# A change to a kernel

A Trainium2 kernel in raw Bass for eight cores. Each change is traced through the code before it is run; then its result is given, and at the end why.

## The inputs

From the reference program:

~~~python
D_MODEL = 1024
BATCH = 1
SEQ = 512
DEPTH = 1
MLA_HEADS = 8
MLA_NOPE = 64
MLA_ROPE = 32
MLA_V = 64
Q_LORA = 384
KV_LORA = 256
ROPE_THETA = 10000.0
MLA_QK = MLA_NOPE + MLA_ROPE
MLA_WIDTH = MLA_HEADS * MLA_V
DIL_HEADS = 8
DIL_HEAD_DIM = 64
DIL_PATTERNS = ((128, 1), (512, 4), (2048, 16))
DIL_WIDTH = DIL_HEADS * DIL_HEAD_DIM
BLOCK = 128
N_BRANCH = 2
D_FF = 4 * D_MODEL
LN_EPS = 1e-5
RMS_EPS = 1e-6
NEG = -1e30
ALPHA = (2 * DEPTH) ** 0.25
BETA = (8 * DEPTH) ** -0.25
SPLITS = (Q_LORA,
          Q_LORA + KV_LORA,
          Q_LORA + KV_LORA + MLA_ROPE,
          Q_LORA + KV_LORA + MLA_ROPE + 3 * DIL_WIDTH)
IN_WIDTH = Q_LORA + KV_LORA + MLA_ROPE + 3 * DIL_WIDTH + N_BRANCH * D_MODEL
kernel_name = 'hybrid_mla_dilated_gated_deepnorm'
_drawn_inputs = setup_inputs
def setup_inputs(seed: int = 0) -> dict:
    key = jax.random.key(seed)
    ks = jax.random.split(key, 20)
    f32 = jnp.float32
    def nrm(k, shape, fan_in, scale=1.0):
        return jax.random.normal(k, shape, f32) * (fan_in ** -0.5) * scale
    def gain(k, shape):
        return 1.0 + 0.02 * jax.random.normal(k, shape, f32)
    def small(k, shape):
        return 0.02 * jax.random.normal(k, shape, f32)
    L_ = DEPTH
    return {
        'x': jax.random.normal(ks[0], (BATCH, SEQ, D_MODEL), f32),
        'w_in': nrm(ks[1], (L_, D_MODEL, IN_WIDTH), D_MODEL),
        'b_gate': small(ks[2], (L_, N_BRANCH, D_MODEL)),
        'g_q_a': gain(ks[3], (L_, Q_LORA)),
        'w_uq': nrm(ks[4], (L_, Q_LORA, MLA_HEADS * MLA_QK), Q_LORA),
        'g_kv_a': gain(ks[5], (L_, KV_LORA)),
        'w_ukv': nrm(ks[6], (L_, KV_LORA, MLA_HEADS * (MLA_NOPE + MLA_V)), KV_LORA),
        'w_o_mla': nrm(ks[7], (L_, MLA_WIDTH, D_MODEL), MLA_WIDTH, BETA),
        'w_o_dil': nrm(ks[8], (L_, DIL_WIDTH, D_MODEL), DIL_WIDTH, BETA),
        'w_out': nrm(ks[9], (L_, D_MODEL, D_MODEL), D_MODEL, BETA),
        'ln1_g': gain(ks[10], (L_, D_MODEL)),
        'ln1_b': small(ks[11], (L_, D_MODEL)),
        'w_ff1': nrm(ks[12], (L_, D_MODEL, D_FF), D_MODEL, BETA),
        'w_ff2': nrm(ks[13], (L_, D_FF, D_MODEL), D_FF, BETA),
        'ln2_g': gain(ks[14], (L_, D_MODEL)),
        'ln2_b': small(ks[15], (L_, D_MODEL)),
    }
def setup_inputs(seed=0):
    import zlib
    import numpy as np
    out = dict(_drawn_inputs(seed))
    spreads = {}
    factors = {'b_gate': 8.0,
     'g_q_a': 8.0,
     'w_uq': 2.756,
     'g_kv_a': 8.0,
     'ln1_g': 8.055,
     'ln1_b': 7.835,
     'ln2_g': 8.24,
     'ln2_b': 8.232}
    for name, (base, spread) in spreads.items():
        noise = np.random.default_rng([zlib.crc32(name.encode()), seed]).standard_normal(out[name].shape)
        drawn = base * np.exp(spread * noise) if base else spread * noise
        out[name] = __import__('jax').numpy.asarray(drawn.astype(out[name].dtype))
    for name, factor in factors.items():
        out[name] = (out[name] * factor).astype(out[name].dtype)
    return out
~~~

## The kernel

This version passes the check below. Parts that the changes do not touch are left out, as marked.

~~~python
from contextlib import ExitStack
import numpy as np
import concourse.bass as bass
from concourse import mybir
F32 = mybir.dt.float32
F32R = mybir.dt.float32r
ALU = mybir.AluOpType
ACT = mybir.ActivationFunctionType
AX = mybir.AxisListType
P = 128
D, S, DFF = 1024, 512, 4096
NCORES = 8
OWN = S // NCORES
RANGE = 2 * OWN
KD, KF = D // P, DFF // P
NT = S // P
DKEYS = 384
ND = DKEYS // P
HEADS, NOPE, ROPE, VD = 8, 64, 32, 64
QK, HALF = NOPE + ROPE, ROPE // 2
PAIRS = HEADS // 2
QL, KVL = 384, 256
NQL, NKVL = QL // P, KVL // P
KVR = KVL + ROPE
DW = HEADS * 64
# ... lines 26 to 28 left out
NEG = -1e30
ALPHA = 2.0 ** 0.25
MLA_SCALE, DIL_SCALE = QK ** -0.5, 64 ** -0.5
SLOPES = [2.0 ** (-8.0 * (i + 1) / HEADS) for i in range(HEADS)]
PATTERNS = ((128, 1), (512, 4), (2048, 16))
FB = 1024
NFB = DFF // FB
FT = FB // P
WIDTHS = [("ident", P), ("fold", OWN), ("average", P), ("difference", P), ("dist", DKEYS), ("count", DKEYS), ("slope", PAIRS),
          ("cos_k", NT * HALF), ("sin_k", NT * HALF), ("cos_q", HALF), ("sin_q", HALF)]
AT, _at = {}, 0
# ... lines 40 to 44 left out
COL_GQ, COL_GKV, COL_BG = 0, NQL, NQL + NKVL
# ... lines 46 to 58 left out
""".split()]
UNITS = ([("lora", k) for k in range(KD)] + [("dv", i) for i in range(KD // 2)] + [("dqk", k) for k in range(KD - 2)]
         + [("uq", k) for k in range(NQL)] + [("dqk", k) for k in range(KD - 2, KD)] + [u for u in MIDDLE if u[0] in ("z", "ukv", "o")]
# ... lines 62 to 80 stand in the diff
ORDER += _units("lora", 0, KD) + [("lora_end", 0)]
ORDER += _units("dv", 0, 1) + [("lora_norm", 0)] + _units("dv", 1, KD // 2) + [("dv_end", 0)]
ORDER += _units("dqk", 0, 2) + [("kv_t", 0)] + _units("dqk", 2, 4) + [("qa_t", 0)] + _units("dqk", 4, 6)
ORDER += _units("uq", 0, NQL) + [("uq_end", 0)] + _units("dqk", 6, KD) + [("dqk_end", 0)]
ORDER += [("unit", UN[_u]) if _u in UN else _u for _u in MIDDLE] + _units("out", 0, KD) + [("norm", 0), ("norm_end", 0)]
for _b in range(NFB):
    ORDER += _units("ff1", _b * KD, _b * KD + 4)
    if _b:
        ORDER += [("hidden", _b - 1)]
# ... lines 90 to 120 stand in the diff
    own = list(range(base + parity, base + RANGE, 2))
    near = [t for t in range(base - RANGE, base + RANGE) if t >= 0 and t not in own]
    far = [t for t in range(0, max(base - RANGE, 0)) if t % 2 == parity]
    first = own + near + far
    assert len(first) <= DKEYS
    return np.array(first + [t for t in range(S) if t not in first])
def constants(core):
# ... lines 128 to 130 left out
    t[:, AT["fold"]] = np.tile(np.eye(OWN), (2, 1))
    rows = np.tile(order[:OWN], 2)[:, None]
# ... lines 133 to 145 left out
    own = np.tile(ang[:OWN], (2, 1))
# ... lines 147 to 149 left out
def causal_mask(core):
    order = tokens_of(core)
    return np.where(order[None, :] <= np.tile(order[:OWN], 2)[:, None], 0.0, NEG).astype(np.float32)
def layer_kernel(nc, a, out):
    st, early = ExitStack(), ExitStack()
    with st:
        def sb(name, shape, dt=F32, stack=st):
            return stack.enter_context(nc.sbuf_tensor(name, shape, dt))
# ... lines 158 to 166 stand in the diff
        cst_l = sb("constants", [P, LASTING])
        identr = sb("identity_rounded", [P, P], F32R)
# ... lines 169 to 174 stand in the diff
        qat = sb("q_a_t", [P, NQL, 2, OWN], F32R, early)
        vd = sb("dil_values", [P, ND, 2, DW], F32R, early)
# ... lines 177 to 181 left out
        qr3 = sb("q_rotary_t", [3 * ROPE, HEADS * OWN], F32R, early)
        qbm = sb("mla_queries_t", [P, PAIRS, 2, P], F32R, early)
# ... lines 184 to 211 stand in the diff
            return cst_l[:, at] if at.stop <= LASTING else cst_a[:, at.start - LASTING:at.stop - LASTING]
        ident, fold = const("ident"), const("fold")
# ... lines 214 to 229 left out
        raw_in = [sem(f"raw_in{n}") for n in range(NRAW + NLATE)]
        cst_in, cols_in, rows_in, mask_in = sem("cst_in"), sem("cols_in"), [sem(f"rows_in{n}") for n in range(2)], sem("mask_in")
        w_high, w_high_vector, w_low, w_low_pool, unit_done = (sem(n) for n in ("w_high", "w_high_vector", "w_low", "w_low_pool", "unit_done"))
        eps_set, zero_set = sem("eps_set"), sem("zero_set")
        qa_half, qa_sum, qa_sq, qa_dev, qa_normed = sem("qa_half"), sem("qa_sum"), sem("qa_sq"), sem("qa_dev"), sem("qa_normed")
        kv_read, kv_dev, kv_normed, k_rot = sem("kv_read"), sem("kv_dev"), sem("kv_normed"), sem("k_rot")
        dv_high, dv_low, dq_read, dk_high, dk_low = sem("dv_high"), sem("dv_low"), sem("dq_read"), sem("dk_high"), sem("dk_low")
        kvt_ps, kvt_high, kvt_low = sem("kvt_ps"), sem("kvt_high"), sem("kvt_low")
        qat_ps, qat_high, qat_low = sem("qat_ps"), sem("qat_high"), sem("qat_low")
        uq_read, q_rot, dqt_ps, dqt_high, dqt_low = sem("uq_read"), sem("q_rot"), sem("dqt_ps"), sem("dqt_high"), sem("dqt_low")
        qt_ps, qt_high, qt_low = sem("qt_ps"), sem("qt_high"), sem("qt_low")
# ... lines 241 to 253 stand in the diff
        def load(u):
            kind, n = u
            rows = slice(n * P, (n + 1) * P)
# ... lines 257 to 270 left out
                j = n % PAIRS
                return [(0, a[("w_o_dil", "w_o_mla")[n // PAIRS]][0][j * P:(j + 1) * P, :])]
# ... lines 273 to 289 stand in the diff
            RAW_COUNT[u] = _count[SLOT[n]]
        def raw_place(u):
# ... lines 292 to 298 stand in the diff
        def parts(u):
            src = raw_place(u)
# ... lines 301 to 315 stand in the diff
                    sp.wait_ge(pv_ps, PAIRS)
                elif SLOT[n] - NRAW in AFTER_LAST:
                    sp.wait_ge(sc_ps, 2 * PAIRS)
                for first, src in load(u):
                    sp.dma_start(raw_place(u)[:, first:first + src.shape[1]], src).then_inc(raw_in[SLOT[n]], 16)
                if n == SLOT.index(NRAW + AFTER_VALUES.start):
                    sp.wait_ge(pv_ps, PAIRS)
# ... lines 323 to 329 stand in the diff
                    sp.dma_start(cst_a[:, :], a["const"][:, LASTING:CONST_W]).then_inc(cst_in, 16)
                    sp.dma_start(cols[:, :], a["cols"]).then_inc(cols_in, 16)
            sp.wait_ge(rows_set, 2)
            sp.dma_start(out[:, 0:S], rows[0:OWN, 1, :]).then_inc(out_done, 16)
            sp.wait_ge(out_done, 32)
        @block.gpsimd
# ... lines 336 to 344 stand in the diff
            for q in (qbd, qbm):
                nc.gpsimd.memset(q[:, :, :, :].rearrange("p j s n -> p (j s n)").bitcast(F32), 0.0).then_inc(zero_set, 1)
            pool.dma_start(maskr[:, :], a["mask"]).then_inc(mask_in, 16)
            pool.dma_start(identr[:, :], a["const"][:, AT["ident"]]).then_inc(mask_in, 16)
            def dilated_bias(j):
# ... lines 350 to 354 left out
                nc.gpsimd.tensor_scalar(bias[:, j % 2, :], const("dist"), const("slope")[:, j:j + 1], None, ALU.mult).then_inc(pchain, 1)
                pool.wait_ge(pchain, j + 1)
                nc.gpsimd.tensor_tensor(bias[:, j % 2, :], bias[:, j % 2, :], const("count"), ALU.add).then_inc(bias_set, 1)
            def residual():
                pool.wait_ge(rows_in[0], 16 * 5)
# ... lines 360 to 366 stand in the diff
                elif kind == "max" and n + 2 < PAIRS:
# ... lines 368 to 371 left out
        def _(act):
            copy = ACT.Copy
# ... lines 374 to 381 stand in the diff
                ins.then_inc(w_high, 1)
            def done(kind, n):
                act.wait_ge(unit_done, UN[(kind, n)] + 1)
# ... lines 385 to 449 left out
            def exp(g):
# ... lines 451 to 454 left out
                src, factor = (prob[:, n, 0:w], 1.0) if g < PAIRS else (bank[n][:, :], MLA_SCALE)
                nc.scalar.activation(prob[:, n, 0:w], src, ACT.Exp, bias=nm[:, n:n + 1], scale=factor,
                                     accum_out=rs[:, n:n + 1]).then_inc(exp_set, 1)
            def p_split(g):
                w = DKEYS if g < PAIRS else S
                act.wait_ge(pt_ps, g + 1)
                if g >= 2:
                    act.wait_ge(pv_ps, g - 1)
                nc.scalar.activation(pt(g)[:, 0, 0:w], bank[2 + g % 2][:, 0:w], copy).then_inc(pt_high, 1)
            def pv_out(g):
# ... lines 465 to 496 stand in the diff
            def ff1_end(b):
# ... lines 498 to 515 stand in the diff
                    lora_norm()
# ... lines 517 to 538 left out
                elif kind == "pv_out":
                    pv_out(n)
                elif kind == "z_end":
# ... lines 542 to 549 stand in the diff
                    ff1_end(n)
                elif kind == "hidden":
                    hidden(n)
        @block.vector
        def _(dve):
            links = [0]
            def link(ins):
                links[0] += 1
                ins.then_inc(dchain, 1)
                dve.wait_ge(dchain, links[0])
            def low(dst, src, high, signal):
                nc.vector.tensor_tensor(dst, src, high.bitcast(F32), ALU.subtract).then_inc(signal, 1)
            def prep(u):
# ... lines 563 to 572 stand in the diff
                low(lo[:, cl:], src[:, cl:], high[:, cl:], w_low)
# ... lines 574 to 640 left out
            def maximum(g):
                n, w = g % 2, DKEYS if g < PAIRS else S
                dve.wait_ge(sc_ps, g + 1)
                if g < PAIRS:
# ... lines 645 to 649 left out
                    src = prob[:, n, 0:w]
# ... lines 651 to 653 left out
                else:
                    src = bank[n][:, :]
# ... lines 656 to 659 left out
            def scale(g):
                n, w = g % 2, DKEYS if g < PAIRS else S
                dve.wait_ge(exp_set, g + 1)
                link(nc.vector.reciprocal(rr[:, n:n + 1], rs[:, n:n + 1]))
                nc.vector.tensor_scalar(prob[:, n, 0:w], prob[:, n, 0:w], rr[:, n:n + 1], None, ALU.mult).then_inc(p_set, 1)
            def p_split(g):
# ... lines 666 to 676 stand in the diff
                if e < 2:
                    dve.wait_ge(cols_in, 16)
                    b_gate = cols[:, COL_BG + e * KD:COL_BG + (e + 1) * KD].unsqueeze(2).broadcast_to([P, KD, OWN])
                    nc.vector.tensor_tensor(zt[:, e, :].rearrange("p (k n) -> p k n", k=KD), ps.rearrange("p (k n) -> p k n", k=KD),
                                            b_gate, ALU.add).then_inc(zt_read, 1)
                elif e == 2:
                    dve.wait_ge(gate_set, 2)
                    nc.vector.tensor_tensor(mb[:, :], ps, zt[:, 1, :], ALU.mult).then_inc(zt_read, 1)
                else:
                    for c in range(2):
                        cs = slice(c * S // 2, (c + 1) * S // 2)
# ... lines 688 to 713 stand in the diff
                buf = rows[:, n, :]
                dve.wait_ge(stat_ps, n + 1)
# ... lines 716 to 721 left out
                dve.wait_ge(dev_set, n + 1)
                link(nc.vector.reciprocal(std[:, n, 2:3], std[:, n, 1:2]))
# ... lines 724 to 748 stand in the diff
                    lora_norm()
# ... lines 750 to 767 left out
                elif kind == "scale":
# ... lines 769 to 778 stand in the diff
                    norm(n)
                elif kind == "norm_end":
# ... lines 781 to 794 stand in the diff
                return ins
            def three(out_, stationary, moving, first, last):
# ... lines 797 to 799 left out
            def lora(k, slot):
# ... lines 801 to 806 left out
            def dv(i, slot):
# ... lines 808 to 813 left out
            def dqk(k, slot):
# ... lines 815 to 822 left out
            def uq(k, slot):
                if k == 0:
                    pe.wait_ge(kvt_low, NKVL + 1)
                    pe.wait_ge(qat_low, NQL)
                for b, cs in ((6, slice(0, HEADS * NOPE)), (7, slice(HEADS * NOPE, HEADS * QK))):
# ... lines 828 to 886 stand in the diff
                pe.wait_ge(kv_normed, NT)
# ... lines 888 to 918 left out
            def latent(i):
# ... lines 920 to 922 left out
                if j == 0:
                    split(("ukv", n))
                if i < 3:
# ... lines 926 to 932 stand in the diff
                    else:
                        stationary, moving = lambda s: kvt[:, k, s, j * P:(j + 1) * P], lambda m: ring[:, slot, m, k * DW:(k + 1) * DW]
                    ins = three(bank[UKV_BANK[i]][:, :], stationary, moving, k == 0, k == NKVL - 1)
                ins.then_inc(unit_done if j == PAIRS - 1 else ukv_ps, 1)
# ... lines 937 to 967 left out
            def pv(g):
# ... lines 969 to 975 stand in the diff
                j, v, tiles = g % PAIRS, (vd, vm)[g // PAIRS], (ND, NT)[g // PAIRS]
                for t in range(tiles):
# ... lines 978 to 980 left out
            def z_t(e):
                if e == 0:
                    pe.wait_ge(qt_low, 3)
                else:
                    pe.wait_ge(zt_read, e)
# ... lines 986 to 1028 stand in the diff
                    unit(n)
                elif kind == "kv_t":
# ... lines 1031 to 1054 left out
def kernel(**inputs):
# ... lines 1056 to 1059 left out
    w_ukv = np.asarray(inputs["w_ukv"]).reshape(1, KVL, HEADS, NOPE + VD)
    shared["w_ukv"] = np.concatenate([w_ukv[..., :NOPE].reshape(1, KVL, DW), w_ukv[..., NOPE:].reshape(1, KVL, DW)], axis=2)
# ... lines 1062 to 1068 stand in the diff
        own = dict(shared, x_t=np.ascontiguousarray(x[order].T), mask=causal_mask(core), const=constants(core),
                   x_own=np.concatenate([x[order[:OWN], :S], x[order[:OWN], S:]]))
# ... lines 1071 to 1078 left out
~~~

## The check

Each version is built for the chip and then run in the instruction-level simulator with its race detector on. The run must end, and the outputs must be finite and agree with the reference within bounds. A version can fail by a data race, a semaphore race, a deadlock, NaN or inf, wrong values, a read of memory that it has not written, or a refusal by the build. The simulator fills memory that was never written with NaN and refuses most reads of bytes that still belong to an earlier tile.

## Change 1, to the kernel above

~~~diff
--- before.py
+++ after.py
@@ -62,19 +62,28 @@
          + [("out", k) for k in range(KD)] + [("ff1", i) for i in range(NFB * KD)] + [("ff2", k) for k in range(KF)])
 UN = {u: n for n, u in enumerate(UNITS)}
 UNIT_W = {"lora": C_DQ, "uq": HEADS * QK}
-NRING = 6
+RINGED = ("lora", "dv", "dqk", "uq", "ukv")
+RING_UNITS = [u for u in UNITS if u[0] in RINGED]
+RN = {u: n for n, u in enumerate(RING_UNITS)}
+NRING = 5
 LAG = 1
-NORM_FIRST = 2
-NRAW, NLATE = 9, 10
-LOADS = []
+NRAW, NLATE = 11, 20
+LOADS, SPLITS = [], []
 for _n, _u in enumerate(UNITS):
     if _n < KD:
         LOADS.append(("x", _n))
+        SPLITS.append(("x", _n))
     LOADS.append(_u)
+    if _u in RN:
+        SPLITS.append(_u)
 LN = {u: n for n, u in enumerate(LOADS)}
+SN = {u: n for n, u in enumerate(SPLITS)}
 AHEAD = NRING - LAG
 UKV_BANK = [2, 3, 4, 2, 3, 4, 2, 3]
-POOL_LOW, POOL_LOW_FF2, VECTOR_HIGH = 0.38, 0.345, 96
+POOL_LOW, VECTOR_HIGH = 0.38, 96
+def place_of(tile):
+    return (tile % (KD // 2)) * 2 + tile // (KD // 2)
+BY_PLACE = sorted(range(KD), key=place_of)
 ORDER = []
 def _units(kind, lo, hi):
     return [("unit", UN[(kind, n)]) for n in range(lo, hi)]
@@ -90,31 +99,27 @@
     ORDER += _units("ff1", _b * KD + 4, (_b + 1) * KD) + [("ff1_end", _b)]
 ORDER += _units("ff2", 0, 4) + [("hidden", NFB - 1)] + _units("ff2", 4, KF) + [("norm", 1), ("norm_end", 1)]
 _steps, ORDER, _split = ORDER, [], 0
-def _split_to(unit):
+def _split_to(n):
     global _split, ORDER
-    end = LN[UNITS[min(unit, len(UNITS) - 1)]] + 1
+    end = SN[RING_UNITS[min(n, len(RING_UNITS) - 1)]] + 1
     ORDER += [("split", n) for n in range(_split, end)]
     _split = max(_split, end)
 _split_to(AHEAD - 1)
-_at = 0
 for _step in _steps:
-    if _step == ("z_t", 3):
-        _split_to(_at + NRING)
     ORDER.append(_step)
-    if _step[0] == "unit":
-        _at = _step[1]
-        if _at not in range(UN[("out", KD - NORM_FIRST)], UN[("out", KD - 1)] + 1):
-            _split_to(_at + AHEAD)
-    elif _step == ("norm", 0):
-        _split_to(_at + AHEAD - NORM_FIRST + 1)
-    elif _step == ("norm_end", 0):
-        _split_to(_at + NRING)
-AFTER_SCORES, AFTER_VALUES, AFTER_LAST = range(0, 5), range(5, 6), range(6, NLATE)
+    if _step[0] == "unit" and UNITS[_step[1]] in RN:
+        _split_to(RN[UNITS[_step[1]]] + AHEAD)
+AFTER_RING, AFTER_SCORES, AFTER_VALUES, AFTER_LAST = range(0, 10), range(10, 15), range(15, 16), range(16, NLATE)
 SLOT, BEFORE = list(range(NRAW)), [None] * NRAW
 for _kind, _n in ORDER:
-    _late = {("max", PAIRS - 1): AFTER_SCORES, ("pv_out", PAIRS - 1): AFTER_VALUES, ("max", 2 * PAIRS - 1): AFTER_LAST}.get((_kind, _n), ())
-    SLOT += [NRAW + _s for _s in _late] + ([SLOT[_n]] if _kind == "split" else [])
-    BEFORE += [None for _s in _late] + ([_n] if _kind == "split" else [])
+    _late = {("latent", 2 * PAIRS - 1): AFTER_RING, ("max", PAIRS - 1): AFTER_SCORES, ("pv_out", PAIRS - 1): AFTER_VALUES,
+             ("max", 2 * PAIRS - 1): AFTER_LAST}.get((_kind, _n), ())
+    SLOT += [NRAW + _s for _s in _late]
+    BEFORE += [None for _s in _late]
+    _left = SPLITS[_n] if _kind == "split" else UNITS[_n] if _kind == "unit" and UNITS[_n] not in RN else None
+    if _left is not None:
+        SLOT.append(SLOT[LN[_left]])
+        BEFORE.append(_left)
 def tokens_of(core):
     r, parity = divmod(core, 2)
     base = RANGE * r
@@ -158,9 +163,9 @@
         def sem(name):
             return st.enter_context(nc.semaphore(name))
         raw = sb("raw_loads", [P, NRAW, FB])
-        ring = sb("weight_parts", [P, NRING, 2, FB], F32R)
-        xs = sb("x_own", [P, KD, 2, OWN], F32R)
-        ot = sb("attention_out_t", [P, 2 * PAIRS, 2, OWN], F32R)
+        xs = sb("x_own_parts", [P, KD, 2, OWN], F32R)
+        xo = sb("x_own", [P, KD, OWN])
+        ot = sb("attention_out_t", [P, 2 * PAIRS, OWN])
         zraw = sb("projection_halves", [P, 2, FB])
         zt = sb("gates_t", [P, 2, KD * OWN])
         mb = sb("mixed_b", [P, KD * OWN])
@@ -169,6 +174,7 @@
         maskr = sb("causal_mask_rounded", [P, S], F32R)
         cols = sb("columns", [P, COLS_W])
         eps = sb("eps", [P, 2])
+        ring = sb("weight_parts", [P, NRING, 2, FB], F32R, early)
         kd = sb("dil_keys_t", [P, PAIRS, 2, DKEYS], F32R, early)
         qbd = sb("dil_queries_t", [P, PAIRS, 2, P], F32R, early)
         qa = sb("q_a_then_bias", [P, 2, QL], F32, early)
@@ -184,28 +190,26 @@
         cst_a = sb("attention_constants", [P, CONST_W - LASTING], F32, early)
         stat = sb("row_statistics", [P, 32], F32, early)
         early.close()
-        late = sb("late_raw_loads", [P, AFTER_SCORES.stop * FB])
-        sb("gap", [P, (PAIRS * 2 * (DKEYS + P) + 2 * QL + NQL * 2 * OWN) - AFTER_SCORES.stop * FB])
+        late_r = sb("late_raw_loads_of_ring", [P, len(AFTER_RING) * FB])
+        late = sb("late_raw_loads", [P, len(AFTER_SCORES) * FB])
+        sb("gap", [P, (PAIRS * 2 * (DKEYS + P) + 2 * QL + NQL * 2 * OWN) - len(AFTER_SCORES) * FB])
         late_v = sb("late_raw_loads_of_values", [P, len(AFTER_VALUES) * FB])
         res = sb("residual", [P, S])
         lng1 = sb("ln1_gain", [P, S])
         lnb1 = sb("ln1_bias", [P, S])
         lng2 = sb("ln2_gain", [P, S])
         late_k = sb("late_raw_loads_of_keys", [P, len(AFTER_LAST) * FB])
-        ff = sb("hidden_t", [P, KF, 2, OWN], F32R)
-        mixt = sb("mixed_t", [P, KD, 2, OWN], F32R)
-        ht = sb("h_t", [P, KD, 2, OWN], F32R)
+        ff = sb("hidden_t", [P, KF, OWN])
+        mixt = sb("mixed_t", [P, KD * OWN])
+        ht = sb("h_t", [P, KD * OWN])
         ma = sb("mixed_a", [P, KD * OWN])
-        relu = sb("relu", [P, 2, FT * OWN])
-        fsq = sb("relu_squared", [P, 2, FT * OWN])
         rows = sb("rows", [P, 2, S])
-        half = sb("other_half", [P, 2, S])
         hres = sb("h_residual", [P, S])
         lnb2 = sb("ln2_bias", [P, S])
         bns = sb("bn_statistics", [P, 2, 6])
         mv = sb("mean_variance_of_halves", [P, 2, 2])
         mvd = sb("mean_variance_difference", [P, 2, 4])
-        std = sb("deviation", [P, 2, 3])
+        std = sb("deviation", [P, 2, 4])
         bank = [st.enter_context(nc.psum_tensor(f"bank{n}", [P, 512], F32)) for n in range(8)]
         def const(name):
             at = AT[name]
@@ -241,13 +245,12 @@
         ukv_ps, ukv_high, ukv_low = sem("ukv_ps"), sem("ukv_high"), sem("ukv_low")
         bias_set, sc_ps, sc_read, max_set, exp_set, p_set = (sem(n) for n in ("bias_set", "sc_ps", "sc_read", "max_set", "exp_set", "p_set"))
         pt_ps, pt_high, pt_low = sem("pt_ps"), sem("pt_high"), sem("pt_low")
-        pv_ps, o_high, o_low = sem("pv_ps"), sem("o_high"), sem("o_low")
-        z_read, z_read_dve, zt_ps, zt_read, gate_set = sem("z_read"), sem("z_read_dve"), sem("zt_ps"), sem("zt_read"), sem("gate_set")
-        mix_set, mix_high, mix_low = sem("mix_set"), sem("mix_high"), sem("mix_low")
-        half_set, res_set, res_read, stat_set, stat_ps, var_set, dev_set = (
-            sem(n) for n in ("half_set", "res_set", "res_read", "stat_set", "stat_ps", "var_set", "dev_set"))
-        rows_set, ht_ps, ht_high, ht_low = sem("rows_set"), sem("ht_ps"), sem("ht_high"), sem("ht_low")
-        f_read, f_read_dve, f_ps, relu_set, f_sq, f_high, f_low = (sem(n) for n in ("f_read", "f_read_dve", "f_ps", "relu_set", "f_sq", "f_high", "f_low"))
+        pv_ps, o_set = sem("pv_ps"), sem("o_set")
+        z_read, zt_ps, zt_read, gate_set, mix_set = sem("z_read"), sem("zt_ps"), sem("zt_read"), sem("gate_set"), sem("mix_set")
+        res_set, res_read, stat_set, stat_ps, var_set, dev_set = (
+            sem(n) for n in ("res_set", "res_read", "stat_set", "stat_ps", "var_set", "dev_set"))
+        rows_set, ht_ps, ht_first, ht_second = sem("rows_set"), sem("ht_ps"), sem("ht_first"), sem("ht_second")
+        f_read, f_ps, f_set = sem("f_read"), sem("f_ps"), sem("f_set")
         out_done = sem("out_done")
         dchain, pchain = sem("vector_chain"), sem("pool_chain")
         w_in = a["w_in"][0]
@@ -273,17 +276,18 @@
             if kind == "ff1":
                 b, k = divmod(n, KD)
                 return [(0, a["w_ff1"][0][k * P:(k + 1) * P, b * FB:(b + 1) * FB])]
-            name = {"uq": "w_uq", "out": "w_out", "ff2": "w_ff2"}[kind]
+            if kind == "out":
+                k = BY_PLACE[n]
+                return [(0, a["w_out"][0][k * P:(k + 1) * P, :])]
+            name = {"uq": "w_uq", "ff2": "w_ff2"}[kind]
             return [(0, a[name][0][rows, :])]
         def row_vectors(queue, n, gain, shift):
             for c in range(2):
                 b, cs = slice(c * OWN, (c + 1) * OWN), slice(c * S, (c + 1) * S)
                 queue.dma_start(gain[b, :], a[f"ln{n}_g"][:, cs].broadcast_to([OWN, S])).then_inc(rows_in[n - 1], 16)
                 queue.dma_start(shift[b, :], a[f"ln{n}_b"][:, cs].broadcast_to([OWN, S])).then_inc(rows_in[n - 1], 16)
-        def h_tiles(s):
-            return ht[:, :, s, :].rearrange("p (c k) n -> p k c n", c=2)
-        def mixed(buf, c):
-            return buf[:, c * S // 2:(c + 1) * S // 2].rearrange("p (k n) -> p k n", k=KD // 2)
+        def own_tile(buf, tile):
+            return buf[:, place_of(tile) * OWN:(place_of(tile) + 1) * OWN]
         RAW_COUNT, _count = {}, [0] * (NRAW + NLATE)
         for n, u in enumerate(LOADS):
             _count[SLOT[n]] += 16 * len(load(u))
@@ -292,7 +296,7 @@
             slot = SLOT[LN[u]]
             if slot < NRAW:
                 return raw[:, slot, :]
-            for places, buf in ((AFTER_SCORES, late), (AFTER_VALUES, late_v), (AFTER_LAST, late_k)):
+            for places, buf in ((AFTER_RING, late_r), (AFTER_SCORES, late), (AFTER_VALUES, late_v), (AFTER_LAST, late_k)):
                 if slot - NRAW in places:
                     first = (slot - NRAW - places.start) * FB
                     return buf[:, first:first + FB]
@@ -301,15 +305,21 @@
             if u[0] == "x":
                 return src[:, 0:S], xt[:, u[1], 0, :], xt[:, u[1], 1, :], 0, P
             w = UNIT_W.get(u[0], FB)
-            r = UN[u] % NRING
-            return src[:, 0:w], ring[:, r, 0, 0:w], ring[:, r, 1, 0:w], VECTOR_HIGH, int(w * (POOL_LOW_FF2 if u[0] == "ff2" else POOL_LOW))
+            r = RN[u] % NRING
+            return src[:, 0:w], ring[:, r, 0, 0:w], ring[:, r, 1, 0:w], VECTOR_HIGH, int(w * POOL_LOW)
+        def before(u):
+            return UN[RING_UNITS[RN[u] - NRING]] + 1 if RN[u] >= NRING else None
         block = st.enter_context(nc.Block())
         @block.sync
         def _(sp):
             for n, u in enumerate(LOADS):
-                if BEFORE[n] is not None:
-                    sp.wait_ge(w_low, BEFORE[n] + 1)
-                    sp.wait_ge(w_low_pool, BEFORE[n] + 1)
+                if BEFORE[n] in SN:
+                    sp.wait_ge(w_low, SN[BEFORE[n]] + 1)
+                    sp.wait_ge(w_low_pool, SN[BEFORE[n]] + 1)
+                elif BEFORE[n] is not None:
+                    sp.wait_ge(unit_done, UN[BEFORE[n]] + 1)
+                elif SLOT[n] - NRAW in AFTER_RING:
+                    sp.wait_ge(unit_done, UN[("ukv", 1)] + 1)
                 elif SLOT[n] - NRAW in AFTER_SCORES:
                     sp.wait_ge(sc_read, PAIRS)
                 elif SLOT[n] - NRAW in AFTER_VALUES:
@@ -323,7 +333,7 @@
                     sp.dma_start(res[:, :], a["x_own"]).then_inc(rows_in[0], 16)
                     row_vectors(sp, 1, lng1, lnb1)
                 if u == ("ff1", 2 * KD):
-                    sp.wait_ge(o_low, 2 * 2 * PAIRS)
+                    sp.wait_ge(o_set, 2 * 2 * PAIRS)
                     row_vectors(sp, 2, lng2, lnb2)
                 if u == ("lora", KD - 1):
                     sp.dma_start(cst_l[:, :], a["const"][:, 0:LASTING]).then_inc(cst_in, 16)
@@ -336,9 +346,11 @@
         def _(pool):
             def prep(u):
                 src, high, lo, _, c = parts(u)
-                pool.wait_ge(w_high, LN[u] + 1)
-                if u[0] != "x":
-                    pool.wait_ge(w_high_vector, UN[u] + 1)
+                pool.wait_ge(w_high, SN[u] + 1)
+                if u[0] == "x":
+                    nc.gpsimd.tensor_copy(xo[:, u[1], :], src[:, 0:OWN])
+                else:
+                    pool.wait_ge(w_high_vector, RN[u] + 1)
                 nc.gpsimd.tensor_tensor(lo[:, 0:c], src[:, 0:c], high[:, 0:c].bitcast(F32), ALU.subtract).then_inc(w_low_pool, 1)
             nc.gpsimd.memset(eps[:, 0:1], RMS_EPS).then_inc(eps_set, 1)
             nc.gpsimd.memset(eps[:, 1:2], LN_EPS).then_inc(eps_set, 1)
@@ -360,7 +372,7 @@
                 nc.gpsimd.tensor_scalar(res[:, :], res[:, :], ALPHA, None, ALU.mult).then_inc(res_set, 1)
             for kind, n in ORDER:
                 if kind == "split":
-                    prep(LOADS[n])
+                    prep(SPLITS[n])
                 elif kind == "uq_end":
                     dilated_bias(0)
                     dilated_bias(1)
@@ -374,8 +386,8 @@
             def prep(u):
                 src, high, _, c, _ = parts(u)
                 act.wait_ge(raw_in[SLOT[LN[u]]], RAW_COUNT[u])
-                if u[0] != "x" and UN[u] >= NRING:
-                    act.wait_ge(unit_done, UN[u] - NRING + 1)
+                if u[0] != "x" and before(u):
+                    act.wait_ge(unit_done, before(u))
                 ins = nc.scalar.activation(high[:, c:], src[:, c:], copy)
                 if u[0] == "x":
                     ins = nc.scalar.activation(xs[:, u[1], 0, :], src[:, 0:OWN], copy)
@@ -465,32 +477,26 @@
                 act.wait_ge(pv_ps, g + 1)
                 for i in range(2):
                     b, o = slice(64 * i, 64 * i + 64), P * (g % 4) + 64 * i
-                    nc.scalar.activation(ot[b, g, 0, :], bank[4][b, o:o + OWN], copy).then_inc(o_high, 1)
+                    nc.scalar.activation(ot[b, g, :], bank[4][b, o:o + OWN], copy).then_inc(o_set, 1)
             def z_end(e):
                 done(("z", "z", "o", "o")[e], (KD - 1, 2 * KD - 1, PAIRS - 1, 2 * PAIRS - 1)[e])
                 if e >= 2:
                     act.wait_ge(zt_ps, e - 1)
-                for n in range(2 if e < 3 else 1):
-                    nc.scalar.activation(zraw[:, e % 2, n * 512:(n + 1) * 512], bank[6 + n][:, :], copy).then_inc(z_read, 1)
+                w = S if e < 3 else S // 2
+                for c in range(S // w):
+                    nc.scalar.activation(zraw[:, e % 2, c * w:(c + 1) * w], bank[6 + e % 2][:, c * w:(c + 1) * w], copy).then_inc(z_read, 1)
             def sigmoid(e):
                 act.wait_ge(zt_read, e + 1)
                 nc.scalar.activation(zt[:, e, :], zt[:, e, :], ACT.Sigmoid).then_inc(gate_set, 1)
             def z_t(e):
                 if e == 3:
-                    nc.scalar.activation(std[:, 0, 0:1], eps[:, 1:2], ACT.Sqrt)
-                    for c in range(2):
-                        act.wait_ge(mix_set, c + 1)
-                        nc.scalar.activation(mixt[:, c * KD // 2:(c + 1) * KD // 2, 0, :], mixed(ma, c), copy).then_inc(mix_high, 1)
-            def norm(n):
-                done(*(("out", KD - 1), ("ff2", KF - 1))[n])
-                nc.scalar.activation(half[0:OWN, n, :], bank[2][OWN:P, :], copy).then_inc(half_set, 1)
-                nc.scalar.activation(half[OWN:P, n, :], bank[3][0:OWN, :], copy).then_inc(half_set, 1)
+                    nc.scalar.activation(std[:, 0, 3:4], eps[:, 1:2], ACT.Sqrt)
             def norm_end(n):
                 act.wait_ge(var_set, n + 1)
                 nc.scalar.activation(std[:, n, 1:2], std[:, n, 0:1], ACT.Sqrt, bias=eps[:, 1:2]).then_inc(dev_set, 1)
                 if n == 0:
                     act.wait_ge(ht_ps, 1)
-                    nc.scalar.activation(h_tiles(0), bank[4][:, :].rearrange("p (k c n) -> p k c n", k=KD // 2, c=2), copy).then_inc(ht_high, 1)
+                    nc.scalar.activation(ht[:, 0:S // 2], bank[4][:, 0:S // 2], copy).then_inc(ht_first, 1)
                 else:
                     act.wait_ge(rows_set, 2)
                     act.dma_start(out[:, S:D], rows[OWN:P, 1, :]).then_inc(out_done, 16)
@@ -498,18 +504,13 @@
                 done("ff1", (b + 1) * KD - 1)
                 if b >= 2:
                     act.wait_ge(f_ps, b - 1)
-                nc.scalar.activation(zraw[:, b % 2, 0:512], bank[(6, 0)[b % 2]][:, :], copy).then_inc(f_read, 1)
+                nc.scalar.activation(zraw[:, b % 2, 0:S], bank[6 + b % 2][:, :], ACT.Relu).then_inc(f_read, 1)
             def hidden(b):
                 act.wait_ge(f_ps, b + 1)
-                if b >= 2:
-                    act.wait_ge(f_sq, b - 1)
-                nc.scalar.activation(relu[:, b % 2, :], bank[5 - b % 2][:, :], ACT.Relu).then_inc(relu_set, 1)
-                act.wait_ge(relu_set, b + 1)
-                nc.scalar.activation(ff[:, b * FT:(b + 1) * FT, 0, :], relu[:, b % 2, :].rearrange("p (k n) -> p k n", k=FT),
-                                     ACT.Square).then_inc(f_high, 1)
+                nc.scalar.activation(ff[:, b * FT:(b + 1) * FT, :].rearrange("p k n -> p (k n)"), bank[5 - b % 2][:, :], ACT.Square).then_inc(f_set, 1)
             for kind, n in ORDER:
                 if kind == "split":
-                    prep(LOADS[n])
+                    prep(SPLITS[n])
                 elif kind == "lora_end":
                     lora_end()
                 elif kind == "lora_norm":
@@ -542,8 +543,6 @@
                     z_end(n)
                 elif kind == "z_t":
                     z_t(n)
-                elif kind == "norm":
-                    norm(n)
                 elif kind == "norm_end":
                     norm_end(n)
                 elif kind == "ff1_end":
@@ -563,10 +562,10 @@
                 src, high, lo, ch, cl = parts(u)
                 if u[0] != "x":
                     dve.wait_ge(raw_in[SLOT[LN[u]]], RAW_COUNT[u])
-                    if UN[u] >= NRING:
-                        dve.wait_ge(unit_done, UN[u] - NRING + 1)
+                    if before(u):
+                        dve.wait_ge(unit_done, before(u))
                     nc.vector.tensor_copy(high[:, 0:ch], src[:, 0:ch]).then_inc(w_high_vector, 1)
-                dve.wait_ge(w_high, LN[u] + 1)
+                dve.wait_ge(w_high, SN[u] + 1)
                 if u[0] == "x":
                     own = xs[:, u[1], :, :]
                     nc.vector.tensor_tensor(own[:, 1, :], src[:, 0:OWN], own[:, 0, :].bitcast(F32), ALU.subtract)
@@ -666,11 +665,6 @@
                 w = DKEYS if g < PAIRS else S
                 dve.wait_ge(pt_high, g + 1)
                 low(pt(g)[:, 1, 0:w], bank[2 + g % 2][:, 0:w], pt(g)[:, 0, 0:w], pt_low)
-            def pv_out(g):
-                for i in range(2):
-                    b, o = slice(64 * i, 64 * i + 64), P * (g % 4) + 64 * i
-                    dve.wait_ge(o_high, 2 * g + i + 1)
-                    low(ot[b, g, 1, :], bank[4][b, o:o + OWN], ot[b, g, 0, :], o_low)
             def z_t(e):
                 dve.wait_ge(zt_ps, e + 1)
                 ps = bank[5][:, :]
@@ -688,26 +682,13 @@
                         if c:
                             dve.wait_ge(zt_ps, 5)
                         link(nc.vector.tensor_tensor(ma[:, cs], bank[(5, 0)[c]][:, 0:S // 2], zt[:, 0, cs], ALU.mult))
-                        nc.vector.tensor_tensor(ma[:, cs], ma[:, cs], mb[:, cs], ALU.add).then_inc(mix_set, 1)
-                    for c in range(2):
-                        dve.wait_ge(mix_high, c + 1)
-                        tiles = mixt[:, c * KD // 2:(c + 1) * KD // 2, :, :]
-                        low(tiles[:, :, 1, :], mixed(ma, c), tiles[:, :, 0, :], mix_low)
-            def z_end(e):
-                if e == 3:
-                    dve.wait_ge(unit_done, UN[("o", 2 * PAIRS - 1)] + 1)
-                    dve.wait_ge(zt_ps, 2)
-                    nc.vector.tensor_copy(zraw[:, e % 2, 512:1024], bank[7][:, :]).then_inc(z_read_dve, 1)
+                        nc.vector.tensor_tensor(mixt[:, cs], ma[:, cs], mb[:, cs], ALU.add).then_inc(mix_set, 1)
             def norm(n):
                 buf = rows[:, n, :]
                 dve.wait_ge(unit_done, UN[(("out", KD - 1), ("ff2", KF - 1))[n]] + 1)
                 dve.wait_ge(res_set, n + 1)
-                for c in range(2):
-                    b = slice(c * OWN, (c + 1) * OWN)
-                    nc.vector.tensor_tensor(rows[b, n, :], bank[2 + c][b, :], (res, hres)[n][b, :], ALU.add).then_inc(res_read, 1)
-                dve.wait_ge(res_read, 2 * n + 2)
-                dve.wait_ge(half_set, 2 * n + 2)
-                link(nc.vector.tensor_tensor(buf, buf, half[:, n, :], ALU.add))
+                nc.vector.tensor_tensor(buf, bank[2][:, :], (res, hres)[n][:, :], ALU.add).then_inc(res_read, 1)
+                dve.wait_ge(res_read, n + 1)
                 link(nc.vector.bn_stats(bns[:, n, :], buf))
                 nc.vector.bn_aggr(mv[:, n, :], bns[:, n, :]).then_inc(stat_set, 1)
             def norm_end(n):
@@ -724,25 +705,14 @@
                 nc.vector.scalar_tensor_tensor(out=buf, in0=buf, scalar=std[:, n, 2:3], in1=(lnb1, lnb2)[n][:, :],
                                                op0=ALU.mult, op1=ALU.add).then_inc(rows_set, 1)
                 if n == 0:
-                    dve.wait_ge(ht_high, 1)
-                    low(h_tiles(1), bank[4][:, :].rearrange("p (k c n) -> p k c n", k=KD // 2, c=2), h_tiles(0), ht_low)
+                    dve.wait_ge(ht_ps, 2)
+                    nc.vector.tensor_copy(ht[:, S // 2:S], bank[3][:, 0:S // 2]).then_inc(ht_second, 1)
             def ff1_end(b):
-                dve.wait_ge(unit_done, UN[("ff1", (b + 1) * KD - 1)] + 1)
-                if b >= 2:
-                    dve.wait_ge(f_ps, b - 1)
-                nc.vector.tensor_copy(zraw[:, b % 2, 512:1024], bank[(6, 0)[b % 2] + 1][:, :]).then_inc(f_read_dve, 1)
                 if b == 0:
                     nc.vector.tensor_scalar(hres[:, :], rows[:, 0, :], ALPHA, None, ALU.mult).then_inc(res_set, 1)
-            def hidden(b):
-                dve.wait_ge(relu_set, b + 1)
-                nc.vector.tensor_tensor(fsq[:, b % 2, :], relu[:, b % 2, :], relu[:, b % 2, :], ALU.mult).then_inc(f_sq, 1)
-                dve.wait_ge(f_sq, b + 1)
-                dve.wait_ge(f_high, b + 1)
-                tiles = ff[:, b * FT:(b + 1) * FT, :, :]
-                low(tiles[:, :, 1, :], fsq[:, b % 2, :].rearrange("p (k n) -> p k n", k=FT), tiles[:, :, 0, :], f_low)
             for kind, n in ORDER:
                 if kind == "split":
-                    prep(LOADS[n])
+                    prep(SPLITS[n])
                 elif kind == "lora_end":
                     lora_end()
                 elif kind == "lora_norm":
@@ -769,10 +739,6 @@
                     scale(n)
                 elif kind == "p_split":
                     p_split(n)
-                elif kind == "pv_out":
-                    pv_out(n)
-                elif kind == "z_end":
-                    z_end(n)
                 elif kind == "z_t":
                     z_t(n)
                 elif kind == "norm":
@@ -781,14 +747,14 @@
                     norm_end(n)
                 elif kind == "ff1_end":
                     ff1_end(n)
-                elif kind == "hidden":
-                    hidden(n)
         @block.tensor
         def _(pe):
             PASSES = ((0, 0), (0, 1), (1, 0))
             def split(u):
-                pe.wait_ge(w_low, LN[u] + 1)
-                pe.wait_ge(w_low_pool, LN[u] + 1)
+                pe.wait_ge(w_low, SN[u] + 1)
+                pe.wait_ge(w_low_pool, SN[u] + 1)
+            def landed(u):
+                pe.wait_ge(raw_in[SLOT[LN[u]]], RAW_COUNT[u])
             def own(out_, stationary, slot, columns, first, last):
                 for s in range(2):
                     ins = nc.tensor.matmul(out_, stationary, ring[:, slot, s, columns], start=first and s == 0, stop=last and s == 1)
@@ -828,59 +794,55 @@
                     ins = own(bank[b][:, 0:cs.stop - cs.start], qat[:, k, :, :].rearrange("p s n -> p (s n)"), slot, cs,
                               k == 0, k == NQL - 1)
                 return ins
-            def rows_512(stationary, slot, banks, first, last):
-                for n in range(2):
-                    ins = own(bank[banks[n]][:, :], stationary.rearrange("p s n -> p (s n)"), slot, slice(n * 512, (n + 1) * 512), first, last)
+            def rows_1024(stationary, u, acc, first, last):
+                landed(u)
+                for c in range(2):
+                    ins = nc.tensor.matmul(acc[c * OWN:(c + 1) * OWN, :], stationary, raw_place(u)[:, c * S:(c + 1) * S], start=first, stop=last)
                 return ins
-            def z(n, slot):
+            def z(n, u):
+                b, k = divmod(n, KD)
+                if n == 0:
+                    pe.wait_ge(uq_read, 2)
+                return rows_1024(xo[:, k, :], u, bank[6 + b], k == 0, k == KD - 1)
+            def o(g, u):
+                b, j = divmod(g, PAIRS)
+                if j == 0:
+                    pe.wait_ge(z_read, b + 1)
+                pe.wait_ge(o_set, 2 * (g + 1))
+                return rows_1024(ot[:, g, :], u, bank[6 + b], j == 0, j == PAIRS - 1)
+            def out_proj(n, u):
+                if n == 0:
+                    pe.wait_ge(pt_low, 2 * PAIRS)
+                if n % (KD // 2) == 0:
+                    pe.wait_ge(mix_set, n // (KD // 2) + 1)
+                return rows_1024(own_tile(mixt, BY_PLACE[n]), u, bank[2], n == 0, n == KD - 1)
+            def ff1(n, u):
                 b, k = divmod(n, KD)
                 if k == 0:
                     if b == 0:
-                        pe.wait_ge(uq_read, 2)
-                    else:
-                        pe.wait_ge(z_read, 2)
-                return rows_512(xs[:, k, :, :], slot, (6, 7), k == 0, k == KD - 1)
-            def o(g, slot):
-                b, j = divmod(g, PAIRS)
-                if j == 0:
-                    pe.wait_ge(z_read, 2 * (b + 2))
-                pe.wait_ge(o_low, 2 * (g + 1))
-                return rows_512(ot[:, g, :, :], slot, (6, 7), j == 0, j == PAIRS - 1)
-            def out_proj(k, slot):
+                        pe.wait_ge(z_read, 5)
+                        pe.wait_ge(ht_first, 1)
+                        pe.wait_ge(ht_second, 1)
+                    elif b > 1:
+                        pe.wait_ge(f_read, b - 1)
+                return rows_1024(own_tile(ht, k), u, bank[6 + b % 2], k == 0, k == KD - 1)
+            def ff2(k, u):
                 if k == 0:
-                    pe.wait_ge(pt_low, 2 * PAIRS)
-                if k % (KD // 2) == 0:
-                    pe.wait_ge(mix_low, k // (KD // 2) + 1)
-                return rows_512(mixt[:, k, :, :], slot, (2, 3), k == 0, k == KD - 1)
-            def ff1(n, slot):
-                b, k = divmod(n, KD)
-                if k == 0:
-                    if b == 0:
-                        pe.wait_ge(z_read, 7)
-                        pe.wait_ge(z_read_dve, 1)
-                        pe.wait_ge(ht_low, 1)
-                    elif b == 1:
-                        pe.wait_ge(exp_set, 2 * PAIRS)
-                        pe.wait_ge(mix_set, 2)
-                    else:
-                        pe.wait_ge(f_read, b - 1)
-                        pe.wait_ge(f_read_dve, b - 1)
-                first = (6, 0)[b % 2]
-                return rows_512(ht[:, k, :, :], slot, (first, first + 1), k == 0, k == KD - 1)
-            def ff2(k, slot):
-                if k == 0:
-                    pe.wait_ge(res_read, 2)
-                    pe.wait_ge(half_set, 2)
+                    pe.wait_ge(res_read, 1)
                 if k % FT == 0:
-                    pe.wait_ge(f_low, k // FT + 1)
-                return rows_512(ff[:, k, :, :], slot, (2, 3), k == 0, k == KF - 1)
-            USE = {"lora": lora, "dv": dv, "dqk": dqk, "uq": uq, "z": z, "o": o, "out": out_proj, "ff1": ff1, "ff2": ff2}
+                    pe.wait_ge(f_set, k // FT + 1)
+                return rows_1024(ff[:, k // FT * FT + place_of(k % FT), :], u, bank[2], k == 0, k == KF - 1)
+            RINGED_USE = {"lora": lora, "dv": dv, "dqk": dqk, "uq": uq}
+            USE = {"z": z, "o": o, "out": out_proj, "ff1": ff1, "ff2": ff2}
             def unit(n):
                 kind, i = UNITS[n]
                 if kind == "ukv":
                     return
-                split((kind, i))
-                USE[kind](i, n % NRING).then_inc(unit_done, 1)
+                if kind in USE:
+                    USE[kind](i, (kind, i)).then_inc(unit_done, 1)
+                else:
+                    split((kind, i))
+                    RINGED_USE[kind](i, RN[(kind, i)] % NRING).then_inc(unit_done, 1)
             def kv_t():
                 pe.wait_ge(dv_low, ND)
                 pe.wait_ge(cst_in, 32)
@@ -926,7 +888,7 @@
                     pe.wait_ge(dk_low, i + 2)
                 else:
                     pe.wait_ge(ukv_low, i - 2)
-                slot = UN[("ukv", n)] % NRING
+                slot = RN[("ukv", n)] % NRING
                 for k in range(NKVL):
                     if n == 0:
                         stationary, moving = lambda s: ring[:, slot, s, k * DW + j * P:k * DW + (j + 1) * P], lambda m: kvt[:, k, m, :]
@@ -969,7 +931,7 @@
                 if g == 0:
                     pe.wait_ge(ukv_low, 6)
                 else:
-                    pe.wait_ge(o_low, 2 * g)
+                    pe.wait_ge(o_set, 2 * g)
                 if g == PAIRS:
                     pe.wait_ge(ukv_low, 2 * PAIRS)
                 pe.wait_ge(pt_low, g + 1)
@@ -986,43 +948,43 @@
                 if e == 3:
                     pe.wait_ge(exp_set, 2 * PAIRS - 1)
                     for c in range(2):
-                        pe.wait_ge(*((z_read, 7), (z_read_dve, 1))[c])
-                        for k in range(KD // 2):
-                            o = (c * KD // 2 + k) * P
-                            ins = nc.tensor.matmul(bank[(5, 0)[c]][:, k * OWN:(k + 1) * OWN], zraw[:, e % 2, o:o + P], fold, start=True, stop=True)
+                        pe.wait_ge(z_read, 4 + c)
+                        for k in range(2):
+                            o = (2 * c + k) * P
+                            ins = nc.tensor.transpose(bank[(5, 0)[c]][:, k * P:(k + 1) * P], zraw[:, e % 2, o:o + P], ident)
                         ins.then_inc(zt_ps, 1)
                     return
-                pe.wait_ge(z_read, 2 * (e + 1))
-                for k in range(KD):
-                    ins = nc.tensor.matmul(bank[5][:, k * OWN:(k + 1) * OWN], zraw[:, e % 2, k * P:(k + 1) * P], fold, start=True, stop=True)
+                pe.wait_ge(z_read, e + 1)
+                for k in range(KD // 2):
+                    ins = nc.tensor.transpose(bank[5][:, k * P:(k + 1) * P], zraw[:, e % 2, k * P:(k + 1) * P], ident)
                 ins.then_inc(zt_ps, 1)
             def norm(n):
                 if n == 0:
                     pe.wait_ge(mix_set, 1)
                 else:
-                    pe.wait_ge(relu_set, NFB)
+                    pe.wait_ge(f_set, NFB)
                 pe.wait_ge(stat_set, n + 1)
                 for c, name in enumerate(("average", "difference")):
                     ins = nc.tensor.matmul(bank[5][:, 2 * c:2 * c + 2], const(name), mv[:, n, :], start=True, stop=True)
                 ins.then_inc(stat_ps, 1)
             def norm_end(n):
                 if n == 0:
-                    pe.wait_ge(o_low, 2 * 2 * PAIRS)
+                    pe.wait_ge(o_set, 2 * 2 * PAIRS)
                     pe.wait_ge(rows_set, 1)
                     for k in range(KD // 2):
-                        ins = nc.tensor.transpose(bank[4][:, k * P:(k + 1) * P], rows[:, 0, k * P:(k + 1) * P], ident)
-                    ins.then_inc(ht_ps, 1)
+                        ins = nc.tensor.transpose(bank[4 - k // 2][:, k % 2 * P:(k % 2 + 1) * P], rows[:, 0, k * P:(k + 1) * P], ident)
+                        if k % 2:
+                            ins.then_inc(ht_ps, 1)
             def hidden(b):
                 if b == 0:
                     pe.wait_ge(var_set, 1)
                 elif b == 1:
-                    pe.wait_ge(ht_low, 1)
-                else:
-                    pe.wait_ge(relu_set, b - 1)
+                    pe.wait_ge(ht_first, 1)
+                else:
+                    pe.wait_ge(f_set, b - 1)
                 pe.wait_ge(f_read, b + 1)
-                pe.wait_ge(f_read_dve, b + 1)
-                for k in range(FT):
-                    ins = nc.tensor.matmul(bank[5 - b % 2][:, k * OWN:(k + 1) * OWN], zraw[:, b % 2, k * P:(k + 1) * P], fold, start=True, stop=True)
+                for k in range(KD // 2):
+                    ins = nc.tensor.transpose(bank[5 - b % 2][:, k * P:(k + 1) * P], zraw[:, b % 2, k * P:(k + 1) * P], ident)
                 ins.then_inc(f_ps, 1)
             for kind, n in ORDER:
                 if kind == "unit":
@@ -1062,7 +1024,7 @@
     w_uq = np.asarray(inputs["w_uq"]).reshape(1, QL, HEADS, QK)
     shared["w_uq"] = np.concatenate([w_uq[..., :NOPE].reshape(1, QL, HEADS * NOPE), w_uq[..., NOPE:].reshape(1, QL, HEADS * ROPE)], axis=2)
     shared["cols"] = np.concatenate([np.asarray(inputs["g_q_a"]).reshape(NQL, P), np.asarray(inputs["g_kv_a"]).reshape(NKVL, P),
-                                     np.asarray(inputs["b_gate"]).reshape(2 * KD, P)]).T.copy()
+                                     np.asarray(inputs["b_gate"]).reshape(2, KD, P)[:, BY_PLACE].reshape(2 * KD, P)]).T.copy()
     maps = []
     for core in range(NCORES):
         order = tokens_of(core)
~~~

### Trace

1. Hunks, in diff order.
 - Tables: ring numbering `RN`, split numbering `SN`, `NRING` 5, `NRAW` 11, `NLATE` 20, `place_of`, `BY_PLACE`; `SLOT`/`BEFORE` may now name a unit.
 - SBUF: `xo` added; `ot`, `ff`, `mixt`, `ht` become single F32; `ring` moves into `early`; `late_r` is new; `relu`, `fsq`, `half` go; `std` has 4 columns.
 - Semaphores: `o_set`, `ht_first`, `ht_second`, `f_set` replace high/low pairs.
 - Loads: `w_out` rows by `BY_PLACE`; SP waits on splits or `unit_done`.
 - Pool: copy into `xo`. ACT and DVE: `z_end`, `norm`, `ff1_end`, `hidden` are cut down.
 - PE: `rows_1024` multiplies straight from raw slots; `fold` matmuls become transposes; banks 2, 3, 6, 7 are reassigned.
 - Host: `b_gate` is permuted.

2. Split counters. ACT, DVE and Pool walk `SPLITS[n]` in one order, so `w_high`, `w_low` and `w_low_pool` count by `SN`, and `w_high_vector` by `RN`. The first `_split_to(3)` emits x0, lora0, ..., x3, lora3, eight splits. Lora0 then leads to ring unit 4, the free fifth slot. Ring unit 5 takes slot 0 and waits `before(u)` = `UN[lora0]+1` = 1. The last, ukv1 (RN 24), waits for RN 19, which is uq 1. The counts agree.

3. Can SP stall on raw slots? A released slot is appended only after `SLOT[LN[_left]]` is read, so a consumer's load already has an earlier index. There are 129 loads against 11 + 20 + 33 + 96 = 160 entries. Ukv0 is split after uq 1, when 31 splits are done and the list holds 42 entries; its index is 31 plus the z units before it. That leaves room for ten z units. `MIDDLE` is left out, so this count stays open, and nothing printed exceeds it.

4. Do the new late places meet live bytes? `ring` is 5·2·1024 words = 10240; `late_r` is 10·1024 = 10240. Every start from `late` through `ff` therefore keeps its old alignment. `late` is 5120 words and the gap 128, together 5248 as before. `late_r` loads wait `unit_done >= UN[("ukv", 1)] + 1`, raised by the last matmul that reads the ring. MATMULs complete in program order by the Trainium skill's tensor engine page, so the earlier ring reads are over too.

5. `ff` shrinks by 2048 words, so `mixt`, `ht`, `ma`, `rows`, `hres`, `lnb2` slide down onto other early buffers. Is anything there still in use? `mixt` and `ma` are first written after `zt_ps` 4, which follows `z_read` 4, which follows `done("o", 7)`. That needs `o_set` 16, hence the last `pv`. `lnb2` is loaded after `o_set` 16. The small statistics are later, and ACT's dummy Sqrt into `std[:, 0, 3:4]` stands after ACT's `z_end(3)`. All attention reads precede these.
 Space: raw +8 KiB, ring −8, `xo` +2, `ot` −2, and the late part is smaller; no growth.

6. `xo` has no increment of its own. Who orders it? The next Pool instruction raises `w_low_pool`; the GPSIMD page has each core finish its share of N before N+1, and completion joins all eight cores. So the count covers the copy, both for PE and for reuse of the raw slot. PE has passed `split` for lora units, whose `SN` exceeds the x numbers, long before z. The Pool read of `src` waits for `w_high`, which ACT raises after `raw_in`.

7. `rows_1024`. Stationary is [128, 64], moving [128, 512] F32, output partitions 0–63 and 64–127 of one bank. Two accumulation groups are open in one bank: does the second `start` clear the first? The PSUM page makes the zero region bank × written quadrants; groups cover quadrants 0–1 and 2–3. They stay apart. `landed` waits for the full slot count, and the slot's next load waits for that unit's `unit_done`.

8. Banks 6 and 7. Z fills 6 then 7; `o` waits `z_read` 1 and 2. `z_read` totals 1+1+1+2 = 5, and `ff1` 0 waits 5. `ff1` 2 and 3 wait `f_read` 1 and 2. `zraw[:, 0]` at `z_end(2)` waits `zt_ps` 1; at `ff1_end(0)` the earlier PE transposes precede the `ff1` increment.

9. Layout. Transposing block k puts tile k in columns 0–63 and tile k+4 in 64–127, so tile t sits at (t%4)·2 + t//4, exactly `place_of`. `b_gate[:, BY_PLACE]` follows it. For e = 3, c = 0 takes blocks 0, 1 into places 0–3, releasing `out_proj` 0–3; c = 1 gives the rest. `w_out` rows use the same `BY_PLACE[n]`. `ff1` uses natural k with `own_tile(ht, k)`; `ff2` uses `place_of(k % FT)`. Relu before the transpose and Square after it give the same function.

10. Norm. Bank 2 has the [128, 512] halves layout of `x_own`, so one add replaces three. `res_read` reaches 1 and 2, and `ff2` waits 1 before reusing bank 2. Bank 3 takes transposes 2 and 3; its `p_split` copies were finished at `pt_low` 8, awaited before `out_proj`. Bank 4 waits `o_set` 16. `hidden` alternates 5, 4, 5, 4 behind `var_set` 1, `ht_first` 1, `f_set` 1, 2; `norm(1)` waits `f_set` 4.

11. `ff1_end(0)` on DVE lost its `unit_done` wait, yet reads `rows` that DVE wrote. Is that read-after-write open? DVE first waits `ht_ps` 2 in `norm_end(0)`, and PE raises it only after `rows_set` 1. Closed transitively. `res_set` 2 follows the Pool's 1, since `norm(0)` waited for it.

12. Forecast: no fault emerges in the printed lines. The riskiest new access is the DMA into `late_r` over the ring, closed by `sp.wait_ge(unit_done, UN[("ukv", 1)] + 1)`. What remains is the unprinted `MIDDLE` order in step 3. A pass is expected.

Verdict before the run: it passes the check (chance of passing: 85 in 100).

### Result

The version passed the check. It also gave the right result on a Trainium2 chip.

## Why change 1 passed

A near version failed with a data race:

~~~text
RaceCondition: Single-core race (core 0)
WRITE(deviation) without proper synchronization with prior op WRITE(deviation) which is Activation instruction #124, but this WRITE is only synchronized with Activation instructions through #123.
Prior Instruction I-733 : ACT Activation out=[dt.float32@deviation_set:[[6, 128], [1, 1]]] in=[dt.float32@eps_set+1:[[2, 128], [1, 1]], 0, 1, 0] func=ActivationFunctionType.Sqrt 
[cut]
~~~

From that version to this one:

~~~diff
--- before.py
+++ after.py
@@ -210,5 +210,5 @@
         mv = sb("mean_variance_of_halves", [P, 2, 2])
         mvd = sb("mean_variance_difference", [P, 2, 4])
-        std = sb("deviation", [P, 2, 3])
+        std = sb("deviation", [P, 2, 4])
         bank = [st.enter_context(nc.psum_tensor(f"bank{n}", [P, 512], F32)) for n in range(8)]
         def const(name):
@@ -491,5 +491,5 @@
             def z_t(e):
                 if e == 3:
-                    nc.scalar.activation(std[:, 0, 0:1], eps[:, 1:2], ACT.Sqrt)
+                    nc.scalar.activation(std[:, 0, 3:4], eps[:, 1:2], ACT.Sqrt)
             def norm_end(n):
                 act.wait_ge(var_set, n + 1)
~~~

The place that broke in the near version was ACT's early Sqrt in `z_t(3)`, whose result no printed line reads. In the kernel before the change it wrote `std[:, 0, 0:1]`, the word that `norm_end` reads as `std[:, n, 0:1]`. What protected it there was indirect: ACT's `mix_high` copies came after the Sqrt, and DVE waited `dve.wait_ge(mix_high, c + 1)` and, in `norm`, `half_set`; its `w_high` waits for weights split after `z_t(3)` ordered the Sqrt too. This change removes the first two waits and no longer splits those weights, so until `dev_set` DVE waits for no ACT increment issued after the Sqrt.

The near version shows the consequence. Its message names `Activation instruction #124`, a Sqrt whose output starts at offset 0 of `deviation_set` with a row of 6 words (2·3 columns). A later write to `deviation` is synchronized only through #123. The second instruction is cut; likely it is DVE's variance write for n = 0, in left-out lines.

`std` as `[P, 2, 4]` and `nc.scalar.activation(std[:, 0, 3:4], ...)` move the result to column 3. Printed lines use only columns 0 to 2 otherwise, and the left-out lines are unchanged from a three-column `std`, so no second access to column 3 is to be expected. The deciding rule is the message's: two writes of the same bytes by different engines need a wait that covers the earlier one. The version also ran right on the chip; no chip run of the near version is shown.

The trace in hindsight. The pass was reached, but the access that the near run shows as fragile was not tested: step 1 lists "`std` has 4 columns" and step 5 only places the Sqrt in time. The removed `mix_high` and `half_set` waits were never listed with what else they ordered. Step 11 did that work for the removed `unit_done` wait, and its chain holds. Step 3's count (129 loads, 160 entries, room for ten z units) is right and left open on the unprinted `MIDDLE`; the completed run settles that SP does not stall. Step 5's "stands after ACT's `z_end(3)`" and its layout claim also rested on left-out lines; the detector's silence fits them.

To carry over. When a change removes an engine's copies together with the waits on them, list every earlier write of that engine which those waits also ordered, including a dummy activation's unused output, and check that its bytes are shared with no other engine.
